# A change to a kernel

A Trainium2 kernel in raw Bass. Each change is traced through the code before it is run; then its result is given, and at the end why.

## The inputs

From the reference program:

~~~python
D_MODEL = 1024
BATCH = 1
SEQ = 1024
DEPTH = 2
N_MIXERS = 2
EPS = 1e-6
A_HEADS = 8
A_HEAD_DIM = D_MODEL // A_HEADS
A_KEY_DIM = A_HEADS * A_HEAD_DIM
A_VAL_DIM = A_HEADS * A_HEAD_DIM
A_QKV_DIM = 2 * A_KEY_DIM + A_VAL_DIM
A_IN_DIM = A_QKV_DIM + A_VAL_DIM + 2 * A_HEADS
CONV_WIDTH = 4
CHUNK = 64
B_HEADS = 8
B_HEAD_DIM = D_MODEL // B_HEADS
B_WIDTH = B_HEADS * B_HEAD_DIM
B_IN_DIM = 4 * B_WIDTH
Q_BLOCK = 128
N_A_LAYERS = (DEPTH + 1) // 2
N_B_LAYERS = DEPTH // 2
kernel_name = 'hybrid_gated_deltanet_stick_breaking'
_drawn_inputs = setup_inputs
def setup_inputs(seed: int = 0) -> dict:
    key = jax.random.key(seed)
    ks = jax.random.split(key, 14)
    f32 = jnp.float32
    x = jax.random.normal(ks[0], (BATCH, SEQ, D_MODEL), f32)
    norm_w = 1.0 + 0.02 * jax.random.normal(ks[1], (DEPTH, D_MODEL), f32)
    a_w_in = jax.random.normal(ks[2], (N_A_LAYERS, D_MODEL, A_IN_DIM), f32) * D_MODEL ** -0.5
    a_conv_w = jax.random.normal(ks[3], (N_A_LAYERS, CONV_WIDTH, A_QKV_DIM), f32) * CONV_WIDTH ** -0.5
    a_a_log = jnp.log(jax.random.uniform(ks[4], (N_A_LAYERS, A_HEADS), f32, 1.0, 16.0))
    dt = jnp.exp(jax.random.uniform(ks[5], (N_A_LAYERS, A_HEADS), f32, np.log(1e-3), np.log(1e-1)))
    a_dt_bias = dt + jnp.log(-jnp.expm1(-dt))
    a_o_norm = 1.0 + 0.02 * jax.random.normal(ks[6], (N_A_LAYERS, A_HEAD_DIM), f32)
    a_w_out = jax.random.normal(ks[7], (N_A_LAYERS, A_VAL_DIM, D_MODEL), f32) * A_VAL_DIM ** -0.5
    b_w_in = jax.random.normal(ks[8], (N_B_LAYERS, D_MODEL, B_IN_DIM), f32) * D_MODEL ** -0.5
    b_w_out = jax.random.normal(ks[9], (N_B_LAYERS, B_WIDTH, D_MODEL), f32) * B_WIDTH ** -0.5
    final_norm_w = 1.0 + 0.02 * jax.random.normal(ks[10], (D_MODEL,), f32)
    return {'x': x, 'norm_w': norm_w, 'a_w_in': a_w_in, 'a_conv_w': a_conv_w, 'a_a_log': a_a_log,
            'a_dt_bias': a_dt_bias, 'a_o_norm': a_o_norm, 'a_w_out': a_w_out,
            'b_w_in': b_w_in, 'b_w_out': b_w_out, 'final_norm_w': final_norm_w}
def setup_inputs(seed=0):
    import zlib
    import numpy as np
    out = dict(_drawn_inputs(seed))
    spreads = {}
    factors = {}
    for name, (base, spread) in spreads.items():
        noise = np.random.default_rng([zlib.crc32(name.encode()), seed]).standard_normal(out[name].shape)
        drawn = base * np.exp(spread * noise) if base else spread * noise
        out[name] = __import__('jax').numpy.asarray(drawn.astype(out[name].dtype))
    for name, factor in factors.items():
        out[name] = (out[name] * factor).astype(out[name].dtype)
    return out
~~~

## The kernel

This version passes the check below. Parts that the changes do not touch are left out, as marked.

~~~python
from contextlib import ExitStack
from math import log
import concourse.bass as bass
from concourse import mybir
ALU = mybir.AluOpType
ACT = mybir.ActivationFunctionType
F32 = mybir.dt.float32
F32R = mybir.dt.float32r
P = 128
D = 1024
T = 1024
KB = D // P
NC = T // P
H = 8
HALF = 512
MMS = 3 * KB
EPS = 1e-6
LEVELS = 7
BIG = 1e30
LN_EXP = "natural_log_exp_and_others"
class Signal:
    def __init__(self, handle, per, credit=0):
        self.handle, self.per, self.credit = handle, per, credit
    def wait(self, eng, rnd, n):
        eng.wait_ge(self.handle, (rnd + self.credit) * self.per + n)
def build(nc, x, norm_w, a_w_in, a_conv_w, a_a_log, a_dt_bias, a_o_norm, a_w_out,
          b_w_in, b_w_out, final_norm_w, out):
    V, A, G, PE = nc.vector, nc.scalar, nc.gpsimd, nc.tensor
    resid = nc.dram_tensor("resid", (2, KB, P, T), F32).ap()
# ... lines 30 to 35 left out
    with ExitStack() as ctx:
        def sb(name, shape, dt=F32, stack=ctx):
            return stack.enter_context(nc.sbuf_tensor(name, shape, dt))
        def sem(name):
            return ctx.enter_context(nc.semaphore(name))
        psum = ctx.enter_context(nc.psum_tensor("psum", [P, 8, HALF], F32))
        u_hi = sb("u_hi", [P, KB, T], F32R)
        u_lo = sb("u_lo", [P, KB, T], F32R)
        o_all = sb("o_all", [P, H, T])
# ... lines 45 to 48 left out
        ones = sb("ones", [P, P])
# ... lines 50 to 53 left out
        NORM_COL, ONORM_COL = 96, 120
# ... lines 55 to 66 left out
        def sd(name, shape):
            return sb(name, shape, stack=delta_mem)
        upto = sd("upto", [P, P])
        after = sd("after", [P, P])
# ... lines 71 to 76 left out
        curw = sd("curw", [P, 4, 3])
        raw = sd("raw", [P, 2, 3 + T])
        conv = sd("conv", [P, 3, T])
        z_s = sd("z_s", [P, T])
# ... lines 81 to 95 left out
        def flat(t):
            return t[:, :, :].rearrange("p a b -> p (a b)")
        def flat4(t):
            return t[:, :, :, :].rearrange("p a b c -> p (a b c)")
# ... lines 100 to 103 left out
        def part(t, half):
            return t[:, half * HALF:(half + 1) * HALF]
        def o_sq(half):
            return part(flat4(Lb), half)
        def o_rs(half):
            return part(flat4(inv), half)
        def o_nrm(half):
            return part(flat(dec), half)
        delta_mem.close()
        attn_mem = ExitStack()
        def sa(name, shape):
            return sb(name, shape, stack=attn_mem)
# ... lines 116 to 125 left out
        def sig(name, per, credit=0):
            return Signal(sem(name), per, credit)
# ... lines 128 to 131 left out
        proj_ready, proj_taken = sem("proj_ready"), sem("proj_taken")
# ... lines 133 to 144 left out
        convs = sig("convs", 12)
        curw_done = sig("curw_done", 1)
        silus = sig("silus", 4)
# ... lines 148 to 160 left out
        tok_ready = sig("tok_ready", 4)
# ... lines 162 to 173 left out
        o_ready = sig("o_ready", 2)
        osq_done = sig("osq_done", 2)
        o_copied = sig("o_copied", 2)
        osum_ready = sig("osum_ready", 2)
        oln_done = sig("oln_done", 2)
        ors_ready = sig("ors_ready", 2)
        on_done = sig("on_done", 2)
        og_done = sig("og_done", 2)
# ... lines 182 to 200 left out
        def arrive(eng):
            eng.drain().then_inc(phase, 1)
        def all_arrived(eng, n):
            eng.wait_ge(phase, engines * n)
        OUT_A, IN_B, OUT_B = H, H + 2, 2 * H + 2
        LAST = 4 * (OUT_B + 2)
        GATES = (-1, 3)
        def number(q, b):
            return q * 4 + (b + 1)
        def load_w(eng, q, b, src):
            if not (isinstance(q, int) and number(q, b) < 2):
                eng.wait_ge(lo_done, number(q, b) - 1)
            eng.dma_start(w_raw[:, b % 2], src).then_inc(w_in[b % 2], 16)
        def split_hi(q, b):
            A.wait_ge(w_in[b % 2], (q * 2 + (b // 2 + 1 + b % 2)) * 16)
            if not (isinstance(q, int) and number(q, b) < 2):
                A.wait_ge(proj_ready, number(q, b) * 2 - 2)
            A.activation(w_hi[:, b % 2], w_raw[:, b % 2], ACT.Copy).then_inc(hi_done, 1)
        def split_lo(q, b):
            G.wait_ge(hi_done, number(q, b) + 1)
            G.tensor_tensor(w_lo[:, b % 2], w_raw[:, b % 2], w_hi[:, b % 2].bitcast(F32),
                            ALU.subtract).then_inc(lo_done, 1)
        def products(q, b, first, last, u_round=None):
            for m in range(first, last):
                half, k, part = m // MMS, m % MMS // 3, m % 3
                if m == 0:
                    PE.wait_ge(lo_done, number(q, b) + 1)
                if m % MMS == 0 and not (isinstance(q, int) and number(q, b) * 2 + half < 2):
                    PE.wait_ge(proj_taken, number(q, b) * 2 + (half - 1))
                if u_round is not None and m < MMS and part == 0:
                    PE.wait_ge(u_lo_done, KB * u_round + k + 1)
                mm = PE.matmul(psum[:, half], (w_hi, w_hi, w_lo)[part][:, b % 2, k],
                               (u_hi, u_lo, u_hi)[part][:, k, half * HALF:(half + 1) * HALF],
                               start=m % MMS == 0, stop=m % MMS == MMS - 1)
                if m % MMS == MMS - 1:
                    mm.then_inc(proj_ready, 1)
        def project(q, first, last, u_round=None):
            for b in range(4):
                lo, hi = max(first - 2 * MMS * b, 0), min(last - 2 * MMS * b, 2 * MMS)
                if lo < hi:
                    products(q, b, lo, hi, u_round if b == 0 else None)
        class Fill:
            def __init__(self, run, unit):
                self.run, self.unit, self.done = run, unit, 0
            def to(self, products_before):
                while self.run is not None and self.done + self.unit <= products_before:
                    self.run(self.done // self.unit)
                    self.done += self.unit
        QUAD = 4 * 2 * MMS
        AT_SUMS, AT_ARGS, AT_GRAM, AT_TOK = 40, 56, 76, 84
        AT_INV = [86 + n for n in range(2 * LEVELS)]
        AT_REC = [102 + (QUAD - 102) * n // 24 for n in range(25)]
        AT_VT = 14
        AT_Q = [24 + (QUAD - 24) * n // 20 for n in range(21)]
        Q_BLOCKS = list(range(NC - 1, -1, -1))
        GROUPS = [(s, g) for s in range(NC) for g in range((Q_BLOCKS[s] + 4) // 4)]
        def half_of(tensor, half):
            return tensor[:, 4 * half:4 * half + 4, :]
        def bank(n, blocks=4):
            return psum[:, n, 0:blocks * P].rearrange("p (a b) -> p a b", a=blocks)
        def banks(n):
            return psum[:, n:n + 2, :].rearrange("p a b -> p (a b)")
        gate_bank = banks(2).rearrange("p (n c) -> p n c", n=NC)
        CONSTS_A = 10 + 3 * LEVELS
        GATE_RAW = 5
        @block.sync
        def _(sp):
            sp.dma_start(w_raw[:, 1], wa_v[:, :, 4 * D - 112:4 * D + 16]).then_inc(w_in[1], 16)
            for n in range(NC):
                sp.dma_start(o_all[:, n, :], x_v[:, n, :]).then_inc(x_in, 16)
            sp.wait_ge(consts, 1)
            sp.dma_start(rows[0:NORM_COL, :], a_conv_w[0].rearrange("w (b c) -> (w b) c", c=P)
# ... lines 273 to 336 left out
        def _(pool):
            def select(view, base, channel, pattern, op, fill, n):
                pool.wait_ge(consts, n)
                G.affine_select(out=view, in_=view, compare_op=op, fill=fill, base=base,
                                pattern=pattern, channel_multiplier=channel).then_inc(consts, 1)
# ... lines 342 to 367 left out
            def decay_sums(h):
                log_decay = graw[:, h, :].unsqueeze(2).broadcast_to((P, NC, P)) if isinstance(h, int) else \
                    graw[:, bass.ds(h, 1), :].rearrange("p a n -> p (a n)").unsqueeze(2).broadcast_to((P, NC, P))
                if not isinstance(h, int) or h > 0:
                    args_ready.wait(pool, h - 1, 3)
                for mask, dst in ((upto, sumT), (after, sumS)):
                    G.tensor_tensor(dst[:, :, :], mask[:, :].unsqueeze(1).broadcast_to((P, NC, P)),
                                    log_decay, ALU.mult).then_inc(sum_in.handle, 1)
            def head(h, follow):
                fill = Fill(None if not follow else lambda e: e % 2 == 1 and split_next(e // 2), MMS)
                def split_next(b):
                    nb = b + 2
                    split_lo(h + (1 + nb // 4), nb % 4)
                def level_mask(l, g):
                    if l == 0:
                        gram_done.wait(pool, h, 4 if g else 2)
                    else:
                        inv_mm[g].wait(pool, h, 1 if l == 1 else 3 * (l - 1) - 1)
                        if l == 1:
                            t0_done[g].wait(pool, h, 1)
                    G.tensor_tensor(Lb[:, g], half_of(dec, g),
                                    level[:, l:l + 1, :].broadcast_to((P, 4, P)), ALU.mult
                                    ).then_inc(lb_done[g].handle, 1)
                fill.to(AT_ARGS)
                dec_ready.wait(pool, h, 2)
                G.tensor_tensor(decT[:, :, :], decT[:, :, :],
                                upto[:, :].unsqueeze(1).broadcast_to((P, NC, P)), ALU.mult
                                ).then_inc(dec_mask.handle, 1)
                cur_done.wait(pool, h, 1)
                G.tensor_tensor(dec[:, :, :], dec[:, :, :],
                                cur[:, 0, :].unsqueeze(2).broadcast_to((P, NC, P)), ALU.mult
                                ).then_inc(dec_mask.handle, 1)
                fill.to(AT_TOK)
                for g in range(2):
                    level_mask(0, g)
                for l in range(1, LEVELS):
                    fill.to(AT_INV[2 * l - 1])
                    for g in range(2):
                        level_mask(l, g)
                for n in range(NC):
                    fill.to(AT_REC[3 * n + 1])
                    if n == 1 and follow:
                        decay_sums(h + 1)
                fill.to(QUAD)
# ... lines 412 to 441 left out
        def _(act):
# ... lines 443 to 459 left out
            def split_outputs(rnd):
                for k in range(KB):
                    A.activation(u_hi[:, k, :], o_all[:, k, :], ACT.Copy).then_inc(u_hi_done, 1)
            def take(q, b, half, dst):
                act.wait_ge(proj_ready, number(q, b) * 2 + (half + 1))
                A.activation(dst, psum[:, half], ACT.Copy).then_inc(proj_taken, 1)
# ... lines 466 to 468 left out
            def transposed(cb):
                if cb % 2 == 0:
                    for half in range(2):
                        act.wait_ge(xt_ready, 2 * cb + half + 1)
                        A.activation(xT[:, cb, half * HALF:(half + 1) * HALF], psum[:, (2 * cb + half) % 6 + 2],
                                     ACT.Copy).then_inc(xt_act, 1)
                    act.wait_ge(xt_act, cb + 2)
                else:
                    act.wait_ge(xt_dve, cb + 1)
# ... lines 478 to 497 left out
            def silu_a(nh):
# ... lines 499 to 509 left out
                if not first:
                    og_done.wait(act, nh - 1, 2)
                act.wait_ge(proj_taken, number(nh, 3) * 2 + 2)
                A.activation(z_s[:, :], raw[:, 1, 3:], ACT.Silu).then_inc(silus.handle, 1)
                A.preload_act_table_set(LN_EXP)
            beta_l, alpha_l = gate_bank[:, :, P - 16:P - 8], gate_bank[:, :, P - 8:P]
# ... lines 516 to 534 left out
            def head(h, follow):
                fill = Fill(None if not follow else lambda e: take_a(h + 1, e), MMS)
                fill.to(AT_SUMS)
                for n in range(2):
                    sums_ready.wait(act, h, n + 1)
                    A.activation(rs_kq[n], banks(2 + 2 * n), ACT.Ln, bias=eps_d[:, 0:1]).then_inc(ln_done.handle, 1)
                for n in range(2):
                    ln_done.wait(act, h, n + 1)
                    A.activation(rs_kq[n], rs_kq[n], ACT.Exp, scale=-0.5,
                                 bias=(0.0, q_scale[:, 0:1])[n]).then_inc(rs_ready.handle, 1)
                fill.to(AT_ARGS)
                for n, (dst, bk) in enumerate(((flat(decT), 6), (flat(dec), 2), (eg, 4))):
                    args_ready.wait(act, h, n + 1)
                    A.activation(dst, banks(bk), ACT.Exp).then_inc(dec_ready.handle, 1)
                fill.to(AT_TOK)
                for g in range(2):
                    inv_mm[g].wait(act, h, 1)
                    A.activation(half_of(invT, g), bank(2 + 2 * g), ACT.Copy).then_inc(inv_ev[g].handle, 1)
                for l in range(1, LEVELS):
                    fill.to(AT_INV[2 * l - 1])
                    for g in range(2):
                        inv_mm[g].wait(act, h, 3 * l - 1)
                        A.activation(Xs[:, g], bank(2 + 2 * g), ACT.Copy).then_inc(inv_ev[g].handle, 1)
                    if l < LEVELS - 1:
                        fill.to(AT_INV[2 * l])
                        for g in range(2):
                            inv_mm[g].wait(act, h, 3 * l + 1)
                            A.activation(inv[:, g], bank(2 + 2 * g), ACT.Copy).then_inc(inv_ev[g].handle, 1)
                for n in range(NC):
                    fill.to(AT_REC[3 * n + 1])
                    vn_ready.wait(act, h, n + 1)
                    A.activation(v_new[:, :], psum[:, 3, 0:P], ACT.Copy).then_inc(vn_done.handle, 1)
                    fill.to(AT_REC[3 * n + 3])
                    if n % 4 == 3:
                        half = n // 4
                        o_ready.wait(act, h, half + 1)
                        A.activation(o_sq(half), psum[:, 4 + half], ACT.Square).then_inc(osq_done.handle, 1)
                        osum_ready.wait(act, h, half + 1)
                        A.activation(o_rs(half), psum[:, 7], ACT.Ln, bias=eps_d[:, 0:1], scale=1.0 / P
                                     ).then_inc(oln_done.handle, 1)
                        oln_done.wait(act, h, half + 1)
                        A.activation(o_rs(half), o_rs(half), ACT.Exp, scale=-0.5).then_inc(ors_ready.handle, 1)
                if follow:
                    silu_a(h + 1)
# ... lines 579 to 584 left out
            def summed(q):
                def wait_block(cb):
                    act.wait_ge(proj_taken, number(q, cb) * 2 + 2)
                    if q == OUT_A or cb < KB - 2:
                        split_hi(q + (cb + 2) // 4 if cb + 2 < KB else IN_B, (cb + 2) % 4)
                return wait_block
            norm(1, summed(OUT_A))
            arrive(act)
            all_arrived(act, 3)
            def take_b(nh, e):
                b, half = e // 2, e % 2
                if half == 0 and not (isinstance(nh, int) and nh == 0):
                    if b < 2:
                        bqk_done.wait(act, nh - 1, b + 1)
                    elif b == 2:
                        vt_ready.wait(act, nh - 1, 2)
                    else:
                        bg_done.wait(act, nh - 1, 1)
                take(nh + IN_B, b, half, b_raw[:, b, half * HALF:(half + 1) * HALF])
                if half == 1:
                    split_hi(nh + (IN_B + (b + 2) // 4), (b + 2) % 4)
            for e in range(8):
                take_b(0, e)
            def attend(h, follow):
                fill = Fill(None if not follow else lambda e: take_b(h + 1, e), MMS)
                act.wait_ge(proj_taken, number(h + IN_B, 3) * 2 + 2)
# ... lines 611 to 613 left out
                def softplus(s):
                    w, slot, bk = (Q_BLOCKS[s] + 1) * P, s % 2, 2 + 2 * (s % 2)
                    mask_done.wait(act, h, s + 1)
                    A.activation(soft[:, slot, 0:w], banks(bk)[:, 0:w], ACT.Abs).then_inc(soft_a.handle, 1)
                    soft_a.wait(act, h, s + 1)
                    A.activation(soft[:, slot, 0:w], soft[:, slot, 0:w], ACT.Exp, scale=-1.0).then_inc(soft_b.handle, 1)
                    soft_b.wait(act, h, s + 1)
                    A.activation(soft[:, slot, 0:w], soft[:, slot, 0:w], ACT.Ln, bias=1.0).then_inc(soft_c.handle, 1)
# ... lines 622 to 652 left out
        def _(dve):
# ... lines 654 to 671 left out
            def split_outputs(rnd):
                for k in range(KB):
                    dve.wait_ge(u_hi_done, KB * rnd + k + 1)
                    V.tensor_tensor(u_lo[:, k, :], o_all[:, k, :], u_hi[:, k, :].bitcast(F32),
                                    ALU.subtract).then_inc(u_lo_done, 1)
# ... lines 677 to 680 left out
            def transposed(cb):
                if cb % 2 == 1:
                    for half in range(2):
                        dve.wait_ge(xt_ready, 2 * cb + half + 1)
                        V.tensor_copy(xT[:, cb, half * HALF:(half + 1) * HALF],
                                      psum[:, (2 * cb + half) % 6 + 2]).then_inc(xt_dve, 1)
# ... lines 687 to 690 left out
            def by_head(t):
                return t.rearrange("p n h -> p h n")
            dve.wait_ge(gate_act, 1)
            V.tensor_scalar(gtmp[:, 0], gtmp[:, 0], 1.0, None, ALU.add).then_inc(gate_dve, 1)
            dve.wait_ge(gate_dve, 1)
            V.reciprocal(gates[:, :, 0, :], by_head(gtmp[:, 0])).then_inc(gate_dve, 1)
            dve.wait_ge(gate_pe, 1)
            dve.wait_ge(row_in, 32)
            V.tensor_tensor(gtmp[:, 1], gate_bank[:, :, P - 8:P],
                            row_a[:, 1:2, :].broadcast_to((P, NC, H)), ALU.add).then_inc(gate_dve, 1)
            dve.wait_ge(gate_act, 5)
            V.scalar_tensor_tensor(out=gtmp[:, 3], in0=gtmp[:, 1], scalar=0.0, in1=gtmp[:, 2],
                                   op0=ALU.max, op1=ALU.add).then_inc(gate_dve, 1)
            dve.wait_ge(gate_dve, 4)
            V.scalar_tensor_tensor(out=graw[:, :, :], in0=by_head(gtmp[:, 3]), scalar=-1.0,
                                   in1=row_a[:, 2, :].unsqueeze(2).broadcast_to((P, H, NC)),
                                   op0=ALU.mult, op1=ALU.mult).then_inc(gate_dve, 1)
            dve.wait_ge(gate_act, 6)
            V.scalar_tensor_tensor(out=gates[:, :, 1, :],
                                   in0=gtmp[:, 0].rearrange("p n h -> p (n h)").rearrange("p (h n) -> p h n", h=H),
                                   scalar=-1.0, in1=gates[:, :, 0, :],
                                   op0=ALU.mult, op1=ALU.mult).then_inc(gate_dve, 1)
            taps = cols[:, 0:NORM_COL].rearrange("p (w s h) -> p w s h", w=4, s=3)
            def conv_a(nh, s):
                first = isinstance(nh, int) and nh == 0
                if s == 0:
                    w_src = taps[:, :, :, 0] if first else \
                        taps[:, :, :, bass.ds(nh, 1)].rearrange("p w s a -> p w (s a)")
                    V.tensor_copy(curw[:, :, :], w_src).then_inc(curw_done.handle, 1)
                    curw_done.wait(dve, nh, 1)
                    if first:
                        dve.wait_ge(consts, CONSTS_A)
                if s == 2 and not first:
                    tok_ready.wait(dve, nh - 1, 4)
                dve.wait_ge(proj_taken, number(nh, s) * 2 + 2)
                for w in range(4):
                    tap = raw[:, s % 2, w:w + T]
                    if w == 0:
                        V.tensor_scalar(conv[:, s], tap, curw[:, w, s:s + 1], None, ALU.mult
                                        ).then_inc(convs.handle, 1)
                    else:
                        convs.wait(dve, nh, 4 * s + w)
                        V.scalar_tensor_tensor(out=conv[:, s], in0=tap, scalar=curw[:, w, s:s + 1],
                                               in1=conv[:, s], op0=ALU.mult, op1=ALU.add
                                               ).then_inc(convs.handle, 1)
            for s in range(3):
                conv_a(0, s)
            def head(h, follow):
                fill = Fill(None if not follow else
                            lambda e: e in (1, 3, 5) and conv_a(h + 1, e // 2), MMS)
                src = gates[:, h] if isinstance(h, int) else \
                    gates[:, bass.ds(h, 1)].rearrange("p a g n -> p (a g) n")
                dve.wait_ge(gate_dve, 6)
                dve.wait_ge(gate_act, 8)
                V.tensor_copy(cur[:, :, :], src).then_inc(cur_done.handle, 1)
                fill.to(AT_SUMS)
                for n, (dst, s) in enumerate(((kT, 1), (qT, 0))):
                    rs_ready.wait(dve, h, n + 1)
                    V.tensor_tensor(flat(dst), conv[:, s], rs_kq[n], ALU.mult).then_inc(norm_done.handle, 1)
                cur_done.wait(dve, h, 1)
                dec_mask.wait(dve, h, 2)
# ... lines 752 to 755 left out
                                        ).then_inc(gram_done.handle, 1)
                dec_ready.wait(dve, h, 3)
                V.tensor_tensor(flat(qT), flat(qT), eg, ALU.mult).then_inc(qg_done.handle, 1)
                fill.to(AT_TOK)
                for half in range(2):
                    tok_ready.wait(dve, h, half + 1)
                    V.tensor_tensor(half_of(k_tail, half), bank(4 + half),
                                    cur[:, 2, 4 * half:4 * half + 4].unsqueeze(2).broadcast_to((P, 4, P)),
                                    ALU.mult).then_inc(tok_done.handle, 1)
                for half in range(2):
                    tok_ready.wait(dve, h, half + 3)
                    V.tensor_tensor(half_of(v_beta, half), bank(6 + half),
                                    cur[:, 0, 4 * half:4 * half + 4].unsqueeze(2).broadcast_to((P, 4, P)),
                                    ALU.mult).then_inc(tok_done.handle, 1)
                qg_done.wait(dve, h, 1)
                for g in range(2):
                    lb_done[g].wait(dve, h, 1)
                    V.scalar_tensor_tensor(out=inv[:, g], in0=Lb[:, g], scalar=-1.0,
                                           in1=ident[:, :].unsqueeze(1).broadcast_to((P, 4, P)),
                                           op0=ALU.mult, op1=ALU.add).then_inc(t0_done[g].handle, 1)
                for l in range(1, LEVELS):
                    for g in range(2):
                        inv_mm[g].wait(dve, h, 3 * l)
                        V.tensor_tensor(half_of(invT, g), half_of(invT, g), bank(3 + 2 * g), ALU.subtract
                                        ).then_inc(inv_up[g].handle, 1)
                    fill.to(AT_INV[2 * l])
                for n in range(NC):
                    fill.to(AT_REC[3 * n])
                    if n == 0:
                        tok_done.wait(dve, h, 3)
                        V.tensor_copy(rhs[:, :], v_beta[:, 0, :]).then_inc(rhs_done.handle, 1)
# ... lines 787 to 793 left out
                    if n < NC - 1:
# ... lines 795 to 797 left out
                        else:
                            state_done.wait(dve, h, n)
                            V.scalar_tensor_tensor(out=state[:, (n + 1) % 2], in0=state[:, n % 2],
                                                   scalar=cur[:, 3, n:n + 1], in1=psum[:, 6, 0:P],
                                                   op0=ALU.mult, op1=ALU.add).then_inc(state_done.handle, 1)
                    if n % 4 == 3:
                        half = n // 4
                        t = slice(half * HALF, (half + 1) * HALF)
                        dst = o_all[:, h, t] if isinstance(h, int) else \
                            o_all[:, bass.ds(h, 1), t].rearrange("p a t -> p (a t)")
                        osq_done.wait(dve, h, half + 1)
                        V.tensor_scalar(o_nrm(half), psum[:, 4 + half], cols[:, ONORM_COL:ONORM_COL + 1], None,
                                        ALU.mult).then_inc(o_copied.handle, 1)
                        o_copied.wait(dve, h, half + 1)
                        ors_ready.wait(dve, h, half + 1)
                        V.tensor_tensor(o_nrm(half), o_nrm(half), o_rs(half), ALU.mult).then_inc(on_done.handle, 1)
                        on_done.wait(dve, h, half + 1)
                        silus.wait(dve, h, 4)
                        V.tensor_tensor(dst, o_nrm(half), z_s[:, t], ALU.mult).then_inc(og_done.handle, 1)
                fill.to(QUAD)
            with dve.Fori(0, H - 1) as h:
                head(h, True)
            head(H - 1, False)
# ... lines 821 to 823 left out
            def add_residual(q):
                def block_ready(cb):
                    back = (cb // 2 + 1) + (0 if q == OUT_A else KB // 2)
                    dve.wait_ge(res_back[cb % 2], 16 * back)
                    for half in range(2):
                        t = slice(half * HALF, (half + 1) * HALF)
                        dve.wait_ge(proj_ready, number(q, cb) * 2 + half + 1)
                        V.tensor_tensor(xT[:, cb, t], psum[:, half], res_in[:, cb % 2, t], ALU.add
                                        ).then_inc(proj_taken, 1)
                return block_ready
            norm(1, add_residual(OUT_A))
            arrive(dve)
            all_arrived(dve, 3)
            def attend(h, follow):
                dve.wait_ge(proj_taken, number(h + IN_B, 1) * 2 + 2)
                V.tensor_scalar(b_q[:, :], b_raw[:, 0], float(P) ** -0.5, None, ALU.mult).then_inc(bqk_done.handle, 1)
                V.tensor_copy(b_k[:, :], b_raw[:, 1]).then_inc(bqk_done.handle, 1)
                for half in range(2):
                    vt_ready.wait(dve, h, half + 1)
                    V.tensor_copy(half_of(b_v, half), bank(6 + half)).then_inc(vt_done.handle, 1)
                def mask(s):
                    if s < NC:
                        qb = Q_BLOCKS[s]
                        diag = banks(2 + 2 * (s % 2))[:, qb * P:(qb + 1) * P]
                        sc_ready.wait(dve, h, s + 1)
                        V.tensor_tensor(diag, diag, causal[:, :], ALU.min).then_inc(mask_done.handle, 1)
# ... lines 850 to 901 left out
        def _(pe):
            def block_sum(rnd):
                acc_done.wait(pe, rnd, KB - 1)
                for half in range(2):
                    mm = PE.matmul(psum[:, 2 + half], ones[:, :], acc[:, half * HALF:(half + 1) * HALF],
                                   start=True, stop=True)
                mm.then_inc(nsum_ready, 1)
# ... lines 909 to 942 left out
            def head(h, follow):
# ... lines 944 to 969 left out
                dec_ready.wait(pe, h, 3)
                silus.wait(pe, h, 3)
                for s, (src, bk) in enumerate(((flat(kT), 4), (conv[:, 2], 6))):
                    if s == 1:
                        gram_done.wait(pe, h, 2)
                    for half in range(2):
                        for i in range(4):
                            n = 4 * half + i
                            mm = PE.transpose(psum[:, bk + half, i * P:(i + 1) * P],
                                              src[:, n * P:(n + 1) * P], ident[:, :])
                        mm.then_inc(tok_ready.handle, 1)
                tok_done.wait(pe, h, 2)
                for g in range(2):
                    t0_done[g].wait(pe, h, 1)
                    for i in range(4):
                        mm = PE.transpose(psum[:, 2 + 2 * g, i * P:(i + 1) * P], inv[:, g, i], ident[:, :])
                    mm.then_inc(inv_mm[g].handle, 1)
                for l in range(1, LEVELS):
# ... lines 988 to 993 left out
                            mm = PE.matmul(psum[:, 2 + 2 * g, i * P:(i + 1) * P], Lb[:, g, i],
                                           invT[:, 4 * g + i, :], start=True, stop=True)
                        mm.then_inc(inv_mm[g].handle, 1)
                    fill.to(AT_INV[2 * l - 1])
                    for g in range(2):
                        inv_ev[g].wait(pe, h, 2 * l)
                        for i in range(4):
                            mm = PE.matmul(psum[:, 3 + 2 * g, i * P:(i + 1) * P], inv[:, g, i], Xs[:, g, i],
                                           start=True, stop=True)
                        mm.then_inc(inv_mm[g].handle, 1)
                    fill.to(AT_INV[2 * l])
                    if l < LEVELS - 1:
                        for g in range(2):
                            inv_up[g].wait(pe, h, l)
# ... lines 1008 to 1011 left out
                for g in range(2):
                    inv_up[g].wait(pe, h, LEVELS - 1)
                tok_done.wait(pe, h, 4)
                for n in range(NC):
                    if n > 0:
                        state_done.wait(pe, h, n)
                        PE.matmul(psum[:, 2, 0:P], kT[:, n, :], state[:, n % 2], start=True, stop=True
                                  ).then_inc(ks_ready.handle, 1)
                    fill.to(AT_REC[3 * n])
                    rhs_done.wait(pe, h, n + 1)
                    PE.matmul(psum[:, 3, 0:P], invT[:, n, :], rhs[:, :], start=True, stop=True
                              ).then_inc(vn_ready.handle, 1)
                    half, t = n // 4, slice(n % 4 * P, (n % 4 + 1) * P)
                    if n > 0:
                        PE.matmul(psum[:, 4 + half, t], state[:, n % 2], qT[:, n, :], start=True, stop=False)
                    fill.to(AT_REC[3 * n + 1])
                    vn_done.wait(pe, h, n + 1)
                    if n < NC - 1:
                        PE.matmul(psum[:, 6, 0:P], k_tail[:, n, :], v_new[:, :], start=True, stop=True
                                  ).then_inc(su_ready.handle, 1)
                    mm = PE.matmul(psum[:, 4 + half, t], v_new[:, :], decT[:, n, :], start=n == 0, stop=True)
                    if n % 4 == 3:
                        mm.then_inc(o_ready.handle, 1)
                    fill.to(AT_REC[3 * n + 3])
                    if n % 4 == 3:
                        osq_done.wait(pe, h, half + 1)
                        if half == 1:
                            oln_done.wait(pe, h, 1)
                        PE.matmul(psum[:, 7], ones[:, :], o_sq(half), start=True, stop=True
                                  ).then_inc(osum_ready.handle, 1)
                fill.to(QUAD)
                o_copied.wait(pe, h, 2)
                oln_done.wait(pe, h, 2)
            with pe.Fori(0, H - 1) as h:
# ... lines 1046 to 1052 left out
            project(IN_B, 0, QUAD, 2)
            def attend(h, follow):
                fill = Fill(None if not follow else lambda m: project(h + (IN_B + 1), m, m + 1), 1)
                def scores(s):
                    if s >= NC:
                        return
                    w, bk, qb = (Q_BLOCKS[s] + 1) * P, 2 + 2 * (s % 2), Q_BLOCKS[s]
                    if s >= 2:
                        arg_done.wait(pe, h, s - 1)
                    for c in range(0, w, HALF):
                        n = min(HALF, w - c)
                        mm = PE.matmul(psum[:, bk + c // HALF, 0:n], b_q[:, qb * P:(qb + 1) * P],
                                       b_k[:, c:c + n], start=True, stop=True)
                    mm.then_inc(sc_ready.handle, 1)
# ... lines 1067 to 1126 left out
_INS = ["x", "norm_w", "a_w_in", "a_conv_w", "a_a_log", "a_dt_bias", "a_o_norm", "a_w_out",
        "b_w_in", "b_w_out", "final_norm_w"]
def kernel(**inputs):
# ... lines 1130 to 1134 left out
    for name in _INS:
        a = np.ascontiguousarray(inputs[name])
        arrays[f"in_{name}"] = a
        args.append(nc.dram_tensor(f"in_{name}", a.shape, mybir.dt.from_np(a.dtype), kind="ExternalInput").ap())
    out = nc.dram_tensor("out", inputs["x"].shape, F32, kind="ExternalOutput").ap()
# ... lines 1140 to 1143 left out
~~~

## The check

Each version is built for the chip and then run in the instruction-level simulator with its race detector on. The run must end, and the outputs must be finite and agree with the reference within bounds. A version can fail by a data race, a semaphore race, a deadlock, NaN or inf, wrong values, a read of memory that it has not written, or a refusal by the build. The simulator fills memory that was never written with NaN and refuses most reads of bytes that still belong to an earlier tile.

## Change 1, to the kernel above

~~~diff
--- before.py
+++ after.py
@@ -247,9 +247,12 @@
                     self.run(self.done // self.unit)
                     self.done += self.unit
         QUAD = 4 * 2 * MMS
-        AT_SUMS, AT_ARGS, AT_GRAM, AT_TOK = 40, 56, 76, 84
-        AT_INV = [86 + n for n in range(2 * LEVELS)]
-        AT_REC = [102 + (QUAD - 102) * n // 24 for n in range(25)]
+        AT_SUMS, AT_ARGS, AT_GRAM, AT_TOK, AT_T0 = 40, 50, 62, 74, 84
+        AT_INV = [AT_T0 + 2 * n for n in range(2 * LEVELS - 2)]
+        AT_END = QUAD - 16
+        AT_REC = [AT_INV[-1] + (AT_END - AT_INV[-1]) * n // 24 for n in range(25)]
+        TAP_INV = {l: (l - 1,) for l in range(1, 5)}
+        TAP_REC = {n: t for n, t in enumerate(((4,), (5,), (6,), (7,), (), (8,), (9,), (10, 11)))}
         AT_VT = 14
         AT_Q = [24 + (QUAD - 24) * n // 20 for n in range(21)]
         Q_BLOCKS = list(range(NC - 1, -1, -1))
@@ -401,7 +404,7 @@
                 for g in range(2):
                     level_mask(0, g)
                 for l in range(1, LEVELS):
-                    fill.to(AT_INV[2 * l - 1])
+                    fill.to(AT_T0 if l == 1 else AT_INV[2 * l - 3])
                     for g in range(2):
                         level_mask(l, g)
                 for n in range(NC):
@@ -546,29 +549,32 @@
                 for n, (dst, bk) in enumerate(((flat(decT), 6), (flat(dec), 2), (eg, 4))):
                     args_ready.wait(act, h, n + 1)
                     A.activation(dst, banks(bk), ACT.Exp).then_inc(dec_ready.handle, 1)
-                fill.to(AT_TOK)
+                fill.to(AT_T0)
                 for g in range(2):
                     inv_mm[g].wait(act, h, 1)
                     A.activation(half_of(invT, g), bank(2 + 2 * g), ACT.Copy).then_inc(inv_ev[g].handle, 1)
                 for l in range(1, LEVELS):
-                    fill.to(AT_INV[2 * l - 1])
+                    fill.to(AT_INV[2 * l - 2])
                     for g in range(2):
                         inv_mm[g].wait(act, h, 3 * l - 1)
                         A.activation(Xs[:, g], bank(2 + 2 * g), ACT.Copy).then_inc(inv_ev[g].handle, 1)
                     if l < LEVELS - 1:
-                        fill.to(AT_INV[2 * l])
+                        fill.to(AT_INV[2 * l - 1])
                         for g in range(2):
                             inv_mm[g].wait(act, h, 3 * l + 1)
                             A.activation(inv[:, g], bank(2 + 2 * g), ACT.Copy).then_inc(inv_ev[g].handle, 1)
                 for n in range(NC):
-                    fill.to(AT_REC[3 * n + 1])
+                    fill.to(AT_REC[3 * n + 2])
                     vn_ready.wait(act, h, n + 1)
                     A.activation(v_new[:, :], psum[:, 3, 0:P], ACT.Copy).then_inc(vn_done.handle, 1)
                     fill.to(AT_REC[3 * n + 3])
                     if n % 4 == 3:
-                        half = n // 4
-                        o_ready.wait(act, h, half + 1)
-                        A.activation(o_sq(half), psum[:, 4 + half], ACT.Square).then_inc(osq_done.handle, 1)
+                        o_ready.wait(act, h, n // 4 + 1)
+                        A.activation(o_sq(n // 4), psum[:, 4 + n // 4], ACT.Square).then_inc(osq_done.handle, 1)
+                    if n == NC - 1:
+                        fill.to(QUAD)
+                    if n in (5, NC - 1):
+                        half = n // 4 if n == NC - 1 else 0
                         osum_ready.wait(act, h, half + 1)
                         A.activation(o_rs(half), psum[:, 7], ACT.Ln, bias=eps_d[:, 0:1], scale=1.0 / P
                                      ).then_inc(oln_done.handle, 1)
@@ -711,39 +717,39 @@
                                    scalar=-1.0, in1=gates[:, :, 0, :],
                                    op0=ALU.mult, op1=ALU.mult).then_inc(gate_dve, 1)
             taps = cols[:, 0:NORM_COL].rearrange("p (w s h) -> p w s h", w=4, s=3)
-            def conv_a(nh, s):
+            def conv_tap(nh, tap_no):
                 first = isinstance(nh, int) and nh == 0
-                if s == 0:
+                s, w = tap_no // 4, tap_no % 4
+                if tap_no == 0:
                     w_src = taps[:, :, :, 0] if first else \
                         taps[:, :, :, bass.ds(nh, 1)].rearrange("p w s a -> p w (s a)")
                     V.tensor_copy(curw[:, :, :], w_src).then_inc(curw_done.handle, 1)
                     curw_done.wait(dve, nh, 1)
                     if first:
                         dve.wait_ge(consts, CONSTS_A)
-                if s == 2 and not first:
-                    tok_ready.wait(dve, nh - 1, 4)
-                dve.wait_ge(proj_taken, number(nh, s) * 2 + 2)
-                for w in range(4):
-                    tap = raw[:, s % 2, w:w + T]
-                    if w == 0:
-                        V.tensor_scalar(conv[:, s], tap, curw[:, w, s:s + 1], None, ALU.mult
-                                        ).then_inc(convs.handle, 1)
-                    else:
-                        convs.wait(dve, nh, 4 * s + w)
-                        V.scalar_tensor_tensor(out=conv[:, s], in0=tap, scalar=curw[:, w, s:s + 1],
-                                               in1=conv[:, s], op0=ALU.mult, op1=ALU.add
-                                               ).then_inc(convs.handle, 1)
-            for s in range(3):
-                conv_a(0, s)
+                tap = raw[:, s % 2, w:w + T]
+                if w == 0:
+                    if s == 2 and not first:
+                        tok_ready.wait(dve, nh - 1, 4)
+                    dve.wait_ge(proj_taken, number(nh, s) * 2 + 2)
+                    V.tensor_scalar(conv[:, s], tap, curw[:, w, s:s + 1], None, ALU.mult
+                                    ).then_inc(convs.handle, 1)
+                else:
+                    convs.wait(dve, nh, tap_no)
+                    V.scalar_tensor_tensor(out=conv[:, s], in0=tap, scalar=curw[:, w, s:s + 1],
+                                           in1=conv[:, s], op0=ALU.mult, op1=ALU.add
+                                           ).then_inc(convs.handle, 1)
+            for tap_no in range(12):
+                conv_tap(0, tap_no)
             def head(h, follow):
-                fill = Fill(None if not follow else
-                            lambda e: e in (1, 3, 5) and conv_a(h + 1, e // 2), MMS)
+                def taps_at(stops, n):
+                    for tap_no in stops.get(n, ()) if follow else ():
+                        conv_tap(h + 1, tap_no)
                 src = gates[:, h] if isinstance(h, int) else \
                     gates[:, bass.ds(h, 1)].rearrange("p a g n -> p (a g) n")
                 dve.wait_ge(gate_dve, 6)
                 dve.wait_ge(gate_act, 8)
                 V.tensor_copy(cur[:, :, :], src).then_inc(cur_done.handle, 1)
-                fill.to(AT_SUMS)
                 for n, (dst, s) in enumerate(((kT, 1), (qT, 0))):
                     rs_ready.wait(dve, h, n + 1)
                     V.tensor_tensor(flat(dst), conv[:, s], rs_kq[n], ALU.mult).then_inc(norm_done.handle, 1)
@@ -756,7 +762,6 @@
                                         ).then_inc(gram_done.handle, 1)
                 dec_ready.wait(dve, h, 3)
                 V.tensor_tensor(flat(qT), flat(qT), eg, ALU.mult).then_inc(qg_done.handle, 1)
-                fill.to(AT_TOK)
                 for half in range(2):
                     tok_ready.wait(dve, h, half + 1)
                     V.tensor_tensor(half_of(k_tail, half), bank(4 + half),
@@ -778,9 +783,18 @@
                         inv_mm[g].wait(dve, h, 3 * l)
                         V.tensor_tensor(half_of(invT, g), half_of(invT, g), bank(3 + 2 * g), ALU.subtract
                                         ).then_inc(inv_up[g].handle, 1)
-                    fill.to(AT_INV[2 * l])
+                    taps_at(TAP_INV, l)
+                def norm_o(half):
+                    t = slice(half * HALF, (half + 1) * HALF)
+                    dst = o_all[:, h, t] if isinstance(h, int) else \
+                        o_all[:, bass.ds(h, 1), t].rearrange("p a t -> p (a t)")
+                    o_copied.wait(dve, h, half + 1)
+                    ors_ready.wait(dve, h, half + 1)
+                    V.tensor_tensor(o_nrm(half), o_nrm(half), o_rs(half), ALU.mult).then_inc(on_done.handle, 1)
+                    on_done.wait(dve, h, half + 1)
+                    silus.wait(dve, h, 4)
+                    V.tensor_tensor(dst, o_nrm(half), z_s[:, t], ALU.mult).then_inc(og_done.handle, 1)
                 for n in range(NC):
-                    fill.to(AT_REC[3 * n])
                     if n == 0:
                         tok_done.wait(dve, h, 3)
                         V.tensor_copy(rhs[:, :], v_beta[:, 0, :]).then_inc(rhs_done.handle, 1)
@@ -802,19 +816,13 @@
                                                    op0=ALU.mult, op1=ALU.add).then_inc(state_done.handle, 1)
                     if n % 4 == 3:
                         half = n // 4
-                        t = slice(half * HALF, (half + 1) * HALF)
-                        dst = o_all[:, h, t] if isinstance(h, int) else \
-                            o_all[:, bass.ds(h, 1), t].rearrange("p a t -> p (a t)")
                         osq_done.wait(dve, h, half + 1)
                         V.tensor_scalar(o_nrm(half), psum[:, 4 + half], cols[:, ONORM_COL:ONORM_COL + 1], None,
                                         ALU.mult).then_inc(o_copied.handle, 1)
-                        o_copied.wait(dve, h, half + 1)
-                        ors_ready.wait(dve, h, half + 1)
-                        V.tensor_tensor(o_nrm(half), o_nrm(half), o_rs(half), ALU.mult).then_inc(on_done.handle, 1)
-                        on_done.wait(dve, h, half + 1)
-                        silus.wait(dve, h, 4)
-                        V.tensor_tensor(dst, o_nrm(half), z_s[:, t], ALU.mult).then_inc(og_done.handle, 1)
-                fill.to(QUAD)
+                    if n == 5:
+                        norm_o(0)
+                    taps_at(TAP_REC, n)
+                norm_o(1)
             with dve.Fori(0, H - 1) as h:
                 head(h, True)
             head(H - 1, False)
@@ -978,6 +986,7 @@
                             mm = PE.transpose(psum[:, bk + half, i * P:(i + 1) * P],
                                               src[:, n * P:(n + 1) * P], ident[:, :])
                         mm.then_inc(tok_ready.handle, 1)
+                fill.to(AT_T0)
                 tok_done.wait(pe, h, 2)
                 for g in range(2):
                     t0_done[g].wait(pe, h, 1)
@@ -994,14 +1003,14 @@
                             mm = PE.matmul(psum[:, 2 + 2 * g, i * P:(i + 1) * P], Lb[:, g, i],
                                            invT[:, 4 * g + i, :], start=True, stop=True)
                         mm.then_inc(inv_mm[g].handle, 1)
-                    fill.to(AT_INV[2 * l - 1])
+                    fill.to(AT_INV[2 * l - 2])
                     for g in range(2):
                         inv_ev[g].wait(pe, h, 2 * l)
                         for i in range(4):
                             mm = PE.matmul(psum[:, 3 + 2 * g, i * P:(i + 1) * P], inv[:, g, i], Xs[:, g, i],
                                            start=True, stop=True)
                         mm.then_inc(inv_mm[g].handle, 1)
-                    fill.to(AT_INV[2 * l])
+                    fill.to(AT_INV[2 * l - 1])
                     if l < LEVELS - 1:
                         for g in range(2):
                             inv_up[g].wait(pe, h, l)
@@ -1017,14 +1026,14 @@
                         state_done.wait(pe, h, n)
                         PE.matmul(psum[:, 2, 0:P], kT[:, n, :], state[:, n % 2], start=True, stop=True
                                   ).then_inc(ks_ready.handle, 1)
-                    fill.to(AT_REC[3 * n])
+                    fill.to(AT_REC[3 * n + 1])
                     rhs_done.wait(pe, h, n + 1)
                     PE.matmul(psum[:, 3, 0:P], invT[:, n, :], rhs[:, :], start=True, stop=True
                               ).then_inc(vn_ready.handle, 1)
                     half, t = n // 4, slice(n % 4 * P, (n % 4 + 1) * P)
                     if n > 0:
                         PE.matmul(psum[:, 4 + half, t], state[:, n % 2], qT[:, n, :], start=True, stop=False)
-                    fill.to(AT_REC[3 * n + 1])
+                    fill.to(AT_REC[3 * n + 2])
                     vn_done.wait(pe, h, n + 1)
                     if n < NC - 1:
                         PE.matmul(psum[:, 6, 0:P], k_tail[:, n, :], v_new[:, :], start=True, stop=True
@@ -1033,13 +1042,15 @@
                     if n % 4 == 3:
                         mm.then_inc(o_ready.handle, 1)
                     fill.to(AT_REC[3 * n + 3])
-                    if n % 4 == 3:
-                        osq_done.wait(pe, h, half + 1)
-                        if half == 1:
+                    if n == NC - 1:
+                        fill.to(QUAD)
+                    if n in (5, NC - 1):
+                        part_no = n // 4 if n == NC - 1 else 0
+                        osq_done.wait(pe, h, part_no + 1)
+                        if part_no == 1:
                             oln_done.wait(pe, h, 1)
-                        PE.matmul(psum[:, 7], ones[:, :], o_sq(half), start=True, stop=True
+                        PE.matmul(psum[:, 7], ones[:, :], o_sq(part_no), start=True, stop=True
                                   ).then_inc(osum_ready.handle, 1)
-                fill.to(QUAD)
                 o_copied.wait(pe, h, 2)
                 oln_done.wait(pe, h, 2)
             with pe.Fori(0, H - 1) as h:
~~~

### Trace

1. The hunks in order.
- Marks: `AT_*` are renumbered, `AT_INV` has 12 entries, `AT_REC` 25, and `TAP_INV`/`TAP_REC` are new.
- Pool: `level_mask` marks change.
- ACT: marks shift by one, and a new `fill.to(QUAD)` is added in n=7. The Ln/Exp on bank 7 for half 0 moves from n=3 to n=5.
- DVE: `conv_a` becomes `conv_tap` (`curw`, `raw`, `conv`, `convs`). The fills become `taps_at`, and the output tail becomes `norm_o` (`o_nrm`, `o_rs`, `z_s`, `o_all`).
- PE: one new fill, marks shifted, and the bank 7 sum for half 0 at n=5.

2. Numbers. `MMS`=24 and `QUAD`=192. Event e on ACT and Pool fires at the first mark of at least 24(e+1). `AT_INV` is 84, 86, ..., 106. `AT_END`=176 and `AT_REC[n]` = 106 + 70n//24, so [5]=120, [14]=146, [18]=158, [21]=167, [23]=173, [24]=176. The largest `AT_INV` index is 2·6-1 = 11 on PE, and the largest `AT_REC` index is 24. Both exist.

3. ACT takes for the next head: e0 at 40, e1 at 50, e2 at 84. e3 comes at l=4 (`AT_INV[6]`=96), e4 at n=1 (120), e5 at n=4 (146), e6 at n=7 (173), and e7 at the new `fill.to(QUAD)`. Can ACT wait for a projection that PE issues only after ACT's next signal? At l, PE signals `inv_mm` 3l-1, then fills to `AT_INV[2l-2]`, then waits `inv_ev` 2l. ACT fills to the same mark before evacuating, so PE reaches the mark first. At n, PE increments `vn_ready`, fills to `AT_REC[3n+2]`, and only then waits `vn_done`. ACT's fill to that mark is therefore fed. At n=7 both fill to 192 before `osum_ready`. No cycle arises there.

4. PE's own needs inside fills. Starting event e needs e-2 taken. 72 (e3) needs e1, taken at 50. 96 is crossed at l=4 by the mark 98 and needs e2, taken at 84. 120 is first crossed at n=2 (`AT_REC[7]`=126) and needs e3, taken at l=4. 144 (n=4) needs e4, taken at n=1. 168 (n=7) needs e5, taken at n=4. Each is taken at an earlier stage.

5. Weights. Pool runs `split_next(0)` at 50, and `split_next(1)` at the first mark reaching 96. With `fill.to(AT_T0 if l == 1 else AT_INV[2 * l - 3])` that is l=5 (98). Does PE need that low part sooner? Block 2 starts at 96 and uses `split_next(0)`. Block 3 starts at 144, in n=4. Pool's l=5 split needs `hi_done`, whose ACT producer would be the take of e3 at l=4. `take_a` is left out; the printed `take_b` calls `split_hi` after half 1. With that form no wait points forward. The later splits, at n=5 and `QUAD`, serve the head after the next.

6. PE marks in the left-out start of `head` cannot be read. Crossing 48 (50 instead of 56) and 72 (on Pool 74 instead of 84) fires the same events as before, so the values open no new ACT or Pool event there. The added `fill.to(AT_T0)` crosses no multiple of 24 after 74.

7. Tap coverage. `TAP_INV` gives l=1..4 taps 0..3. `TAP_REC` gives n=0..3 taps 4..7, n=4 nothing, n=5 tap 8, n=6 tap 9, n=7 taps 10 and 11. That is twelve increments of `convs`, equal to its `per` of 12. `convs.wait(dve, nh, tap_no)` equals the old `4 * s + w`, and tap 11 waits for 11. Each in-place accumulation waits for its predecessor. All increments come from DVE in one order.

8. Are tap inputs present? Tap 0 at l=1 waits for e1, taken at 50. Tap 4 at n=0 waits for e3, taken at l=4. Tap 8 at n=5 waits for e5, taken at n=4 before `v_new` 4. Going the other way, `raw[:, 0]` is reused by e4 at n=1, after taps 0..3, which DVE issues in l=1..4. `raw[:, 1]` is reused by e6 at n=7, after taps 4..7 (n=0..3). The guard in `take_a` is left out. If it waits for `convs` 4 and 8, both are reachable before DVE needs ACT's following signal.

9. Is `conv` overwritten too soon? `conv[:, 0]` and `conv[:, 1]` are read by DVE into `qT` and `kT`. `qg_done` then follows on DVE and is waited before `t0`; taps start at l=1, after `inv_mm` 3, which descends from `norm_done` consumers. `conv[:, 2]` is read by PE transposes, and tap 8 keeps `tok_ready.wait(dve, nh - 1, 4)`. The Trainium skill's VectorE page says the flush does not make a same-engine read-after-write safe. The new taps have `convs` waits for those, and `curw` has `curw_done`.

10. Half 0 output delayed to n=5. `o_sq(0)` lies in `Lb`, is written by ACT at n=3 and read by PE at n=5. Pool's next `Lb` write is in the next head behind `gram_done`. `o_nrm(0)` lies in `dec`, is written at n=3 with `o_copied`, and is read in `norm_o(0)` after that wait. `o_rs(0)` lies in `inv`, whose PE uses ended before the recurrence. Nothing printed writes these between n=3 and n=5.

11. Deadlock at n=5? DVE has issued state update 5 before `norm_o(0)`, which waits `ors_ready` 1. PE at n=5 passes `vn_done`, fills to 158, waits `osq_done` 1 (given at n=3), and sums into bank 7. ACT has given `v_new` 5 and waits `osum_ready` 1, then runs Ln and Exp. None of them needs DVE's tap 8 or n=6. Closed.

12. Half 1. DVE runs taps 10 and 11, then `norm_o(1)`. ACT completes its fill, then waits `osum_ready` 2. PE waits `osq_done` 2 and `oln_done` 1. The latter protects bank 7 against the half 0 Ln read, as the PSUM page's bank rule requires. `silu_a` waits `og_done(nh-1, 2)` before `z_s`, so the late gating reads old `z_s`.

13. Other banks. Bank 4 is read by Square and then by DVE after `osq_done`, while PE writes bank 5 at n=4. Bank 5 starts with `start=True` at n=4, and no hunk adds or removes a write to bank 5 or its flags. Fills write banks 0 and 1 only, so that state is not altered.

14. Last head: `follow` False gives no fill and `stops.get` is not used, and `norm_o` accepts an integer h. The engines, operand shapes and dtypes of the moved instructions are unchanged, and no memory is added.

15. Weighing. No certain fault is found. The riskiest access is ACT's take of e4 into `raw[:, 0]` at n=1 against taps 0..3; `TAP_INV = {l: (l - 1,) for l in range(1, 5)}` finishes them in time, though the guard itself is hidden in `take_a`. The half 0 delay is closed by `osum_ready.wait(act, h, half + 1)`. The forecast is a pass, with the residual risk in the left-out lines.

Verdict before the run: it passes the check (chance of passing: 84 in 100).

### Result

The version passed the check.

## Why change 1 passed

A near version deadlocked:

~~~text
DeadlockException: Deadlock detected!
simulate(): machine quiescent with 9 timeline(s) still parked — deadlock:
  Core 0: PE waits for PL, PL waits for ACT, ACT waits for PE.
  The program has branches, so an instruction said to be still to come may never run.
  Core 0: PE is stuck at I-3242 (RegisterAlu, just before kernel.py:1003): lb_done0 (Sem158) is 4 and must be >= 5. PL I-380 (TensorTensor, kernel.py:391) adds 1 on each pass of its loop, and PL is stuck in that loop at I-410; 13 more instructions would add to it.
[cut]
~~~

From that version to this one:

~~~diff
--- before.py
+++ after.py
@@ -405,5 +405,5 @@
                     level_mask(0, g)
                 for l in range(1, LEVELS):
-                    fill.to(AT_INV[2 * l - 2])
+                    fill.to(AT_T0 if l == 1 else AT_INV[2 * l - 3])
                     for g in range(2):
                         level_mask(l, g)
~~~

The tightest place is Pool's `fill.to(...)` ahead of `level_mask(l, g)`. Event 3, due at 96, runs `split_next(1)`, whose `split_lo` waits for `hi_done`. ACT supplies that around its take of event 3 (`take_a` is left out; `take_b` shows the form). That take needs PE's first 96 products.

PE reaches 96 at l=4 through `fill.to(AT_INV[2 * l - 2])`, but only after the level matmul that needs Pool's mask 4. With Pool also on `AT_INV[2 * l - 2]`, its l=4 mark is `AT_INV[6]` = 96, so it runs the split before the mask.

The near run shows this: `lb_done0` is 4 (masks 0 to 3), PE needs 5, and PE waits for PL, PL for ACT, ACT for PE. Pool's and ACT's exact waits are cut; `hi_done` and `proj_ready` are likely.

`fill.to(AT_T0 if l == 1 else AT_INV[2 * l - 3])` uses the mark PE reached in level l-1: 94 at l=4, 98 at l=5. The mask goes out first. The kernel before the change was safe because its Pool marks reached 96 only at l=6 (97), after PE's mark 96 at l=5.

The rule comes from the code: an engine's fill before a signal may demand only products that PE issues before waiting for that signal.

On a chip. No chip run of this version is shown, and a pass in the simulator leaves that open.

The trace in hindsight. The forecast was right. Step 5 decided it, placing Pool's split at l=5 (98) and ACT's take of event 3 at l=4, but it never tied this to `lb_done`, and step 15 named another access as riskiest.

Step 4 is false in "120 is first crossed at n=2 (`AT_REC[7]`=126)": `AT_REC[6]` is 106 + 17 = 123, reached by PE at the end of n=1. Event 3 was taken at l=4, so the order holds.

Steps 5, 8 and 15 rested on the left-out `take_a`, and step 6 on PE's left-out marks. The pass settles the doubt about the `raw` guard and these marks for the simulated run only.

To carry over. When fill marks are moved in a kernel whose engines pace each other by product counts, check for each fill placed before a signal that PE reaches the products its event depends on before PE waits for that signal.
